# A change to a kernel

A Trainium2 kernel in raw Bass. Each change is traced through the code before it is run; then its result is given, and at the end why.

## The inputs

From the reference program:

~~~python
D_MODEL = 1024
BATCH = 1
SEQ = 512
DEPTH = 1
RET_HEADS = 4
RET_DK = 256
RET_DV = 512
RET_QK = RET_HEADS * RET_DK
RET_V = RET_HEADS * RET_DV
RET_CHUNK = 128
ROPE_BASE = 10000.0
LRU_WIDTH = 1536
LRU_BLOCKS = 8
LRU_BLOCK = LRU_WIDTH // LRU_BLOCKS
CONV_WIDTH = 4
LRU_C = 8.0
N_GROUPS = 4
EXPERTS_PER_GROUP = 8
N_EXPERTS = N_GROUPS * EXPERTS_PER_GROUP
TOP_K = 2
D_EXPERT = 512
MOE_ROWS = 128
IN_WIDTHS = (RET_QK, RET_QK, RET_V, RET_V, LRU_WIDTH, LRU_WIDTH, 2 * D_MODEL)
LN_EPS = 1e-5
DEEPNORM_ALPHA = (2.0 * DEPTH) ** 0.25
DEEPNORM_BETA = (8.0 * DEPTH) ** -0.25
kernel_name = 'hybrid_retention_rglru_hmoe_deepnorm'
~~~

The reference program's inputs, by name, type and shape:

~~~text
x: float32 [1, 512, 1024]
w_in: float32 [1, 1024, 11264]
b_merge: float32 [1, 2048]
conv_w: float32 [1, 4, 1536]
conv_b: float32 [1, 1536]
w_rg_r: float32 [1, 8, 192, 192]
b_rg_r: float32 [1, 1536]
w_rg_i: float32 [1, 8, 192, 192]
b_rg_i: float32 [1, 1536]
lru_lambda: float32 [1, 1536]
w_ret_o: float32 [1, 2048, 1024]
w_lru_o: float32 [1, 1536, 1024]
w_out: float32 [1, 1024, 1024]
ln1_g: float32 [1, 1024]
ln1_b: float32 [1, 1024]
w_group: float32 [1, 1024, 4]
b_group: float32 [1, 4]
w_exp_router: float32 [1, 1024, 32]
b_exp_router: float32 [1, 32]
w_e_gate: float32 [1, 32, 1024, 512]
w_e_up: float32 [1, 32, 1024, 512]
w_e_down: float32 [1, 32, 512, 1024]
ln2_g: float32 [1, 1024]
ln2_b: float32 [1, 1024]
~~~

## The kernel

This version passes the check below. Parts that the changes do not touch are left out, as marked.

~~~python
from contextlib import ExitStack
import numpy as np
import concourse.bass as bass
from concourse import mybir
F32 = mybir.dt.float32
F32R = mybir.dt.float32r
BF16 = mybir.dt.bfloat16
I32 = mybir.dt.int32
ALU = mybir.AluOpType
ACT = mybir.ActivationFunctionType
AX = mybir.AxisListType.X
ds = bass.ds
P = 128
TOKENS, D = 512, 1024
TT = TOKENS // P
KD = D // P
# ... lines 17 to 19 left out
GROUPS, PER_GROUP, EXPERTS, FE = 4, 8, 32, 512
# ... lines 21 to 27 left out
ROWS = 64
BLOCKS = TOKENS // ROWS
MAX_OVERFLOW = (2 * TOKENS) // ROWS - 1
LIST_COLS = BLOCKS * EXPERTS
OVER = (BLOCKS - 1) * EXPERTS
# ... lines 33 to 38 left out
U_QK0 = U_LO + 16
U_HEAD = U_QK0 + 4
U_LAST = U_HEAD + 48
U_GRET = U_LAST + 8
# ... lines 43 to 49 stand in the diff
    def __init__(self, base, j=0, i=0, per=0, ring=RING):
        assert per % ring == 0
        self.at = (base, i, per, ring)
        self.n = base + j + per * i
        self.j = j
        self.slot = (base + j) % ring
        self.fill = (base + j) // ring + (per // ring) * i + 1
    def ahead(self, d):
        base, i, per, ring = self.at
        return Unit(base, self.j + d, i, per, ring)
class Steps:
# ... lines 61 to 67 left out
    def enter(self, i, per):
        self.more, self.start, self.per = i * per, self.done, per
    def leave(self, times):
        assert self.done - self.start == self.per, (self.done - self.start, self.per)
        self.more, self.done = 0, self.start + self.per * times
def layer(nc, io, out):
    ctx = ExitStack()
    with ctx:
        BASE = 16896
        ctx.enter_context(nc.sbuf_tensor("fence", [P, 53000], F32))
        def at(name, kb, shape, dt=F32):
            return nc.alloc_sbuf_tensor_at(name, shape, dt, offset=BASE + int(kb * 1024))
# ... lines 80 to 82 left out
        xt_hi, xt_lo = at("xt_hi", 0, [P, KD, TOKENS], F32R), at("xt_lo", 16, [P, KD, TOKENS], F32R)
        raw = at("raw", 32, [P, RING, 1024])
        w_hi, w_lo = at("w_hi", 48, [P, RING, 1024], F32R), at("w_lo", 64, [P, RING, 1024], F32R)
        merge = at("merge", 80, [P, KD, TOKENS])
# ... lines 87 to 97 left out
        acc = at("acc", 96, [P, KD, TOKENS])
# ... lines 99 to 108 left out
        g_ret = at("g_ret", 176, [P, KD, TOKENS])
        mrg_hi, mrg_lo = at("mrg_hi", 160, [P, KD, TOKENS], F32R), at("mrg_lo", 176, [P, KD, TOKENS], F32R)
        wo_hi, wo_lo = at("wo_hi", 0, [P, KD, D], F32R), at("wo_lo", 128, [P, KD, D], F32R)
        ln1 = at("ln1", 32, [P, 2, D])
        x_res = at("x_res", 48, [P, TT, D])
# ... lines 114 to 120 stand in the diff
        silu, h_sb = at("silu", 144, [P, FE]), at("h_sb", 146, [P, FE])
        ht_hi, ht_lo = at("ht_hi", 148, [P, FE], F32R), at("ht_lo", 150, [P, FE], F32R)
        ln2 = at("ln2", 160, [P, 2, D])
        y_rows = at("y_rows", 80, [P, TT, 2 * D])
# ... lines 125 to 137 left out
        lists = small("lists", LIST_COLS, I32)
        cur_rate = small("cur_rate", 12)
        x_idx, y_idx = small("x_idx", 1, I32), small("y_idx", 1, I32)
        ovf_row = small("ovf_row", 2 * 16 + 1, I32)
# ... lines 142 to 148 left out
        w_rt = rt("w_rt", KD * 36)
        b_rt = rt("b_rt", 36)
        iota_g, iota_e = rt("iota_g", 4), rt("iota_e", 8)
        hot_g, hot_1, hot_2, e8 = rt("hot_g", 16), rt("hot_1", 32), rt("hot_2", 32), rt("e8", 32)
        slot_i, red, res = rt("slot_i", 32, I32), rt("red", 4), rt("res", 64)
        val = rt("val", 8, I32)
        assert rt_kb[0] <= 204.25
        ones_bf, tri_bf = at("ones_bf", 153.25, [P, P], BF16), at("tri_bf", 153.5, [P, P], BF16)
        masked, masked_e = at("masked", 154, [P, TT * 32]), at("masked_e", 159, [P, TT * 32])
        mem0, mem1 = at("mem0", 154.5, [P, TT * 32]), at("mem1", 155, [P, TT * 32])
        mem_bf = at("mem_bf", 155.5, [P, TT * 32], BF16)
        lists_x = at("lists_x", 170, [P, LIST_COLS], I32)
        over, over_r = at("over", 171, [P, OVER]), at("over_r", 172, [P, OVER])
        over_s, over_c = at("over_s", 173, [P, OVER]), at("over_c", 174, [P, OVER])
        ovf_col, part = at("ovf_col", 158, [P, 1]), at("part", 158.25, [P, 1])
        addr = at("addr", 158.5, [P, 8], I32)
        addr_f = at("addr_f", 158.75, [P, 16])
        x2_dram = nc.dram_tensor("x2_dram", [TOKENS, D], F32).ap()
        y_dram = nc.dram_tensor("y_dram", [2 * TOKENS, D], F32).ap()
        list_dram = nc.dram_tensor("list_dram", [ROWS * LIST_COLS, 1], I32).ap()
        loaded = [sem(f"weights_loaded{k}") for k in range(RING)]
        hi_done, split_done, units_done = sem("hi_done"), sem("split_done"), sem("units_done")
        vec_in, x_in, vec_turned, vec_ready = sem("vec_in"), [sem(f"x_in{t}") for t in range(TT)], sem("vec_turned"), sem("vec_ready")
# ... lines 172 to 183 left out
        gret_ok, acc_ok, merged, mrg_hi_ok, mrg_split = sem("gret_ok"), sem("acc_ok"), sem("merged"), sem("mrg_hi_ok"), sem("mrg_split")
        ln1_in, res_in = sem("ln1_in"), sem("res_in")
        proj_ok, z_ok, x2_var, x2_std, x2_ok = (sem(n) for n in ("proj_ok", "z_ok", "x2_var", "x2_std", "x2_ok"))
        x2_turned, x2t_ok, routed, x2_stored = sem("x2_turned"), sem("x2t_ok"), sem("routed"), sem("x2_stored")
# ... lines 188 to 191 left out
        m_loaded = [sem(f"m_loaded{k}") for k in range(MRING)]
        m_hi_ok, m_split_ok, m_done = sem("m_hi_ok"), sem("m_split_ok"), sem("m_done")
        xg_in, xe_turned, xe_hi_ok, xe_split = sem("xg_in"), sem("xe_turned"), sem("xe_hi_ok"), sem("xe_split")
        m_silu, h_ok, h_turned, ht_hi_ok, ht_split = sem("m_silu"), sem("h_ok"), sem("h_turned"), sem("ht_hi_ok"), sem("ht_split")
        y_ok, y_sent, y_free, marks, lists_x_ok = sem("y_ok"), sem("y_sent"), sem("y_free"), sem("marks"), sem("lists_x_ok")
# ... lines 197 to 202 left out
        w_gate = io["w_e_gate"][0].rearrange("e (k p) n -> p e k n", p=P)
        w_up = io["w_e_up"][0].rearrange("e (k p) n -> p e k n", p=P)
# ... lines 205 to 211 left out
        def _(sp):
            def load(u, dst_cols, src, k):
                sp.wait_ge(split_done, u.n + 1)
                dst = raw[:, u.slot, 0:dst_cols].rearrange("p (k n) -> p k n", k=k)
                sp.dma_start(dst, src).then_inc(loaded[u.slot], 16)
            def load_cols(u, col):
                load(u, 1024, w_in[:, :, ds(col, P)] if not isinstance(col, int) else w_in[:, :, col:col + P], KD)
            vectors = [("conv_w", V_CONV_W, 48), ("conv_b", V_CONV_B, 12), ("b_rg_r", V_BR, 12),
                       ("b_rg_i", V_BI, 12), ("lru_lambda", V_LAM, 12), ("b_merge", V_MERGE, 16)]
            for name, r, n in vectors:
                src = io[name][0]
                src = src.rearrange("k (t p) -> (k t) p", p=P) if name == "conv_w" else src.rearrange("(t p) -> t p", p=P)
                sp.dma_start(vec_rows[r:r + n, :], src).then_inc(vec_in, 16)
            def load_gates(s):
                sp.wait_ge(rg_split, s + 1)
                for g, w in enumerate((io["w_rg_r"][0], io["w_rg_i"][0])):
                    a = w[ds(2 * s, 1)].rearrange("a i o -> (a i) o")
                    b = w[ds(2 * s + 1, 1)].rearrange("a i o -> (a i) o")
# ... lines 230 to 234 left out
            with sp.Fori(0, 2) as i:
# ... lines 236 to 243 left out
            for k in range(KD):
                load_cols(Unit(U_GREC, k), OFF_MERGE + D + P * k)
            with sp.Fori(0, 4) as i:
                for cc in range(2):
                    for part_k in range(2):
                        load(Unit(U_LO, 2 * cc + part_k, i, 4), 768, w_lru[:, 6 * part_k:6 * part_k + 6, ds(i * 256 + cc * P, P)], 6)
# ... lines 250 to 252 left out
            def load_vg(h, u):
                for j in range(4):
                    load(u.ahead(j), 1024, w_in[:, 2 * j:2 * j + 2, ds(h * DV + OFF_V, DV)] if not isinstance(h, int)
# ... lines 256 to 258 left out
            def load_ret(h, u):
                for j in range(4):
                    rows = w_ret[:, ds(4 * h, 4), 256 * j:256 * j + 256] if not isinstance(h, int) else w_ret[:, 4 * h:4 * h + 4, 256 * j:256 * j + 256]
# ... lines 262 to 267 left out
            w_rt_v = w_rt[:, :].rearrange("p (k n) -> p k n", k=KD)
# ... lines 269 to 273 left out
            with sp.Fori(0, HEADS - 1) as h:
# ... lines 275 to 278 left out
            for k in range(KD):
                load_cols(Unit(U_GRET, k), OFF_MERGE + P * k)
            load_ret(HEADS - 1, Unit(U_RET3))
            for k in range(KD):
                u = Unit(U_OUT, k)
                sp.wait_ge(split_done, u.n + 1)
                sp.dma_start(raw[:, u.slot, :], w_out[k]).then_inc(loaded[u.slot], 16)
# ... lines 286 to 288 left out
            sp.dma_start(ln1[:, 1, :], row(io["ln1_b"])).then_inc(ln1_in, 16)
            sp.dma_start(x_res[:, :, :], io["x"][0].rearrange("(t p) d -> p t d", p=P)).then_inc(res_in, 16)
            sp.wait_ge(mrg_split, KD)
# ... lines 292 to 298 stand in the diff
                for half in range(2):
                    load_m(u.ahead(half), expert(w, e, 4 * half, 4 * half + 4))
            def load_gate_up(e, u):
                load_half(w_gate, e, u)
                load_half(w_up, e, u.ahead(2))
            def load_down(e, u):
                for half in range(2):
# ... lines 306 to 334 stand in the diff
            for t in range(TT):
                sp.wait_ge(f_ok, t + 1)
                sp.dma_start(out_view[t], x2[:, t, :]).then_inc(stored, 16)
            sp.wait_ge(stored, 16 * TT)
        @block.gpsimd
        def _(pool):
            steps = Steps(pool, pool_steps)
# ... lines 342 to 348 left out
            pool.dma_start(list_dram.rearrange("(p n) a -> p (n a)", p=P), lists[:, 0:ROWS * LIST_COLS // P]).then_inc(list_empty, 16)
            pool.wait_ge(ret_out, 8 * HEADS)
            for k in range(KD):
                pool.wait_ge(gret_ok, k + 1)
                steps(pool.tensor_tensor(acc[:, k, :], acc[:, k, :], g_ret[:, k, :], ALU.mult))
                steps.wait()
# ... lines 355 to 358 left out
            pool.iota(part[:, :], pattern=[[1, 1]], base=0, channel_multiplier=1, allow_small_or_imprecise_dtypes=True)
            pool.iota(over_c[:, :], pattern=[[1, OVER]], base=EXPERTS, channel_multiplier=0, allow_small_or_imprecise_dtypes=True)
            pool.iota(val[:, :], pattern=[[2 * P, TT], [1, 2]], base=0, channel_multiplier=2)
            pool.memset(xg[:, :], 0.0)
            pool.memset(ones_bf[:, :], 1.0).then_inc(pads_ok, 1)
            pool.wait_ge(pads_ok, 2)
            pool.affine_select(out=tri_bf[:, :], in_=ones_bf[:, :], compare_op=ALU.is_gt, fill=0.0, base=0,
# ... lines 366 to 369 left out
            for n in range(8):
                pool.indirect_dma_start(list_dram, bass.IndirectOffsetOnAxis(ap=addr[:, n:n + 1], axis=0), val[:, n:n + 1], None).then_inc(scattered, 16)
            def gather(col):
                steps(pool.tensor_copy(x_idx[0:ROWS, :], lists_x[0:ROWS, ds(col, 1)] if not isinstance(col, int) else lists_x[0:ROWS, col:col + 1]))
                steps.wait()
                pool.sem_inc(marks, 1)
                pool.indirect_dma_start(xg[0:ROWS, :], None, x2_dram, bass.IndirectOffsetOnAxis(ap=x_idx[0:ROWS, :], axis=0),
                                        bounds_check=last_x, oob_is_err=False).then_inc(xg_in, 16)
            def scatter(col):
                steps(pool.tensor_copy(y_idx[0:ROWS, :], lists[0:ROWS, ds(col, 1)] if not isinstance(col, int) else lists[0:ROWS, col:col + 1]))
                steps.wait()
                pool.sem_inc(marks, 1)
                pool.indirect_dma_start(y_dram, bass.IndirectOffsetOnAxis(ap=y_idx[0:ROWS, :], axis=0), y_sb[0:ROWS, :], None,
                                        bounds_check=last_y, oob_is_err=False).then_inc(y_sent, 16)
            def send(s, col):
                pool.wait_ge(y_ok, s + 2)
                pool.sem_inc(marks, 1)
                scatter(col)
                pool.wait_ge(y_sent, 16 * s + 16)
                pool.sem_inc(y_free, 1)
            pool.sem_inc(y_free, 1)
            pool.wait_ge(lists_x_ok, 1)
            pool.wait_ge(x2_stored, 16 * TT)
            gather(0)
            pool.wait_ge(xe_turned, 1)
# ... lines 395 to 420 stand in the diff
            def copy(dst, src):
                return act.activation(dst, src, ACT.Copy)
            def split_hi(u):
                act.wait_ge(loaded[u.slot], 16 * u.fill)
                act.wait_ge(units_done, u.n + 1)
                copy(w_hi[:, u.slot, :], raw[:, u.slot, :]).then_inc(hi_done, 1)
            def done(u):
                act.wait_ge(units_done, u.n + 1 + RING)
            act.sem_inc(tanh_ok, 3)
            act.sem_inc(sqrt_ok, 3)
            act.sem_inc(decay_ok, 3)
            for t in range(TT):
                act.dma_start(x_rows[:, t, :], x_view[t]).then_inc(x_in[t], 16)
            for k in range(KD):
                act.wait_ge(xt_turned, k + 1)
                copy(xt_hi[:, k, :], bank[:, k, :]).then_inc(xt_hi_ok, 1)
# ... lines 437 to 456 left out
            def evict_u(s, b, j, u):
# ... lines 458 to 460 left out
                copy(u_ext[:, j, 3:3 + TOKENS], bank[:, j, :])
                act.activation(conv[:, j, :], bank[:, j, :], ACT.Identity, bias=cur_v[:, b, 4, j:j + 1],
                               scale=cur_v[:, b, 3, j:j + 1]).then_inc(u_out, 1)
            with act.Fori(0, 2) as i:
                for half in range(2):
# ... lines 466 to 471 left out
                    else:
                        with act.If(i > 0):
# ... lines 474 to 483 left out
                    copy(rg_hi[:, :, :], rg_raw[:, :, :]).then_inc(rg_hi_ok, 1)
                    for j in range(3):
                        act.wait_ge(conv_ok, 3 * s + j + 1)
                        copy(conv_hi[:, j, :], conv[:, j, :]).then_inc(conv_hi_ok, 1)
# ... lines 488 to 493 left out
            def grec(k):
                done(Unit(U_GREC, k))
                act.activation(merge[:, k, :], bank[:, 4 + k % 2, :], ACT.Sigmoid,
                               bias=vec[:, V_MERGE + KD + k:V_MERGE + KD + k + 1]).then_inc(grec_ok, 1)
# ... lines 498 to 509 left out
            def hi_qk(h, a, b):
                for x in range(a, b):
                    act.wait_ge(roped, 4 * h + x + 1)
                    act.wait_ge(scored, 4 * h + 4)
                    copy(qk_hi[:, x, :], rope_o[:, x, :]).then_inc(qk_hi_ok, 1)
            def hi_ret(h):
                for j in range(4):
                    act.wait_ge(retf_ok, 4 * h + j + 1)
                    act.wait_ge(pv_ok, 4 * h + 8)
                    copy(ret_hi[:, j, :], gated[:, j, :]).then_inc(ret_hi_ok, 1)
# ... lines 520 to 527 left out
            def act_vg(h, u):
# ... lines 529 to 532 left out
                for t in range(TT):
                    copy(v_hi[:, t, :], bank[:, 4 + t, :]).then_inc(v_hi_ok, 1)
                at_p = 0
                for k in range(TT):
                    w = TOKENS - k * P
                    act.wait_ge(masked_ok, 4 * h + k + 1)
                    copy(p_hi[:, at_p:at_p + w], p_f[:, at_p:at_p + w]).then_inc(p_hi_ok, 1)
# ... lines 540 to 552 left out
            with act.Fori(0, HEADS - 1) as h:
# ... lines 554 to 558 left out
            for k in range(KD):
# ... lines 560 to 566 left out
            def split_out_hi(n):
# ... lines 568 to 570 left out
                act.wait_ge(loaded[u.slot], 16 * u.fill)
                act.wait_ge(units_done, U_RET3 + RING)
                copy(wo_hi[:, n - U_OUT, :], raw[:, u.slot, :]).then_inc(hi_done, 1)
            nxt = U_RET3 + 3
            for j in range(4):
# ... lines 576 to 578 left out
                for k in (2 * j, 2 * j + 1):
# ... lines 580 to 582 left out
                    copy(mrg_hi[:, k, :], acc[:, k, :]).then_inc(mrg_hi_ok, 1)
            assert nxt == U_END
            def x2t_out(t):
                act.wait_ge(x2_turned, t + 1)
                if t >= 2:
                    act.wait_ge(routed, t - 1)
                if t == 0:
                    act.wait_ge(qk_split, 4 * HEADS)
                copy(x2_t[:, t % 2, :].rearrange("p (b n) -> p b n", b=2), bank[:, 4:6, :]).then_inc(x2t_ok, 1)
# ... lines 592 to 598 left out
            act.activation(res[:, 8:28], res[:, 8:28], ACT.Exp).then_inc(exp_ok, 1)
            act.wait_ge(x2_stored, 16 * TT)
            for t in range(TT):
                act.activation(x2[:, t, :], x2[:, t, :], ACT.Copy, scale=ALPHA).then_inc(x2a_ok, 1)
# ... lines 603 to 609 stand in the diff
                act.wait_ge(xe_turned, s + 1)
                copy(xe_hi[:, :, :].rearrange("p (b k) n -> p b (k n)", b=2), bank[:, 4:6, :]).then_inc(xe_hi_ok, 1)
            def ht_hi_part(s):
                act.wait_ge(h_turned, s + 1)
                copy(ht_hi[:, :], bank[:, 6, :]).then_inc(ht_hi_ok, 1)
            def silu_part(s, u):
                m_finished(u)
                act.activation(silu[:, :], bank[:, 0, :], ACT.Silu).then_inc(m_silu, 1)
            def y_out(s, u):
                m_finished(u)
                act.wait_ge(y_free, s + 1)
                copy(y_sb[:, :].rearrange("p (b n) -> p b n", b=2), bank[:, 2:4, :]).then_inc(y_ok, 1)
            u = Unit(0, ring=MRING)
            act.wait_ge(proj_ok, TT)
            act.wait_ge(consts_ok, 1)
            m_hi_part(u)
            m_hi_part(u.ahead(1))
            xe_hi_part(0)
            for j in range(4):
                if j == 2:
# ... lines 630 to 662 stand in the diff
        @block.vector
        def _(dve):
            step = Steps(dve, dve_steps)
            def tt(dst, a, b, op):
                return dve.tensor_tensor(dst, a, b, op)
            def sub(dst, a, b_r):
                return dve.tensor_tensor(dst, a, b_r.bitcast(F32), ALU.subtract)
            def split_lo(u):
                dve.wait_ge(hi_done, u.n + 1)
                sub(w_lo[:, u.slot, :], raw[:, u.slot, :], w_hi[:, u.slot, :]).then_inc(split_done, 1)
            def done(u):
                dve.wait_ge(units_done, u.n + 1 + RING)
            dve.sem_inc(split_done, RING)
            dve.sem_inc(rg_split, 1)
            dve.sem_inc(tail_ok, 3)
            dve.sem_inc(lru_split, 3)
            dve.sem_inc(lo_ok, 2)
            dve.sem_inc(ret_split, 4)
            dve.sem_inc(ret_out, 8)
            dve.sem_inc(m_split_ok, MRING)
            dve.wait_ge(vec_turned, 1)
            dve.tensor_copy(vec[:, :], bank[:, 7, 0:V_ROWS]).then_inc(vec_ready, 1)
            for k in range(KD):
                dve.wait_ge(xt_hi_ok, k + 1)
                sub(xt_lo[:, k, :], bank[:, k, :], xt_hi[:, k, :]).then_inc(xt_split, 1)
# ... lines 688 to 730 left out
            def lru_parts(s):
# ... lines 732 to 734 left out
                for j in range(3):
                    k = 3 * s + j
                    at_k = slice(k, k + 1) if isinstance(k, int) else ds(k, 1)
# ... lines 738 to 740 left out
                    sub(lo, s_t[:, j, :], h).then_inc(lru_split, 1)
# ... lines 742 to 750 left out
            def block_vectors(s, b):
# ... lines 752 to 754 left out
                dve.tensor_scalar(cur_v[:, b, :, :], vec_k[:, :, ds(3 * s, 3)], 1.0, None, ALU.mult).then_inc(cur_ok, 1)
            def lru_slots(i, half):
# ... lines 757 to 760 left out
                for j in range(3):
                    if half:
                        tail(s - 1, j)
                    else:
# ... lines 765 to 767 left out
                        with dve.Else():
                            dve.sem_inc(dve_steps, step.done - before)
# ... lines 770 to 776 left out
                sub(rg_lo[:, :, :], rg_raw[:, :, :], rg_hi[:, :, :]).then_inc(rg_split, 1)
                for j in range(3):
                    dve.wait_ge(conv_hi_ok, 3 * s + j + 1)
                    sub(conv_lo[:, j, :], conv[:, j, :], conv_hi[:, j, :]).then_inc(conv_split, 1)
# ... lines 781 to 784 left out
                else:
# ... lines 786 to 788 left out
                    with dve.Else():
                        dve.sem_inc(dve_steps, step.done - before)
# ... lines 791 to 802 left out
            dve.wait_ge(grec_ok, KD)
# ... lines 804 to 819 left out
            def lo_qk(h, a):
                for x in (a, a + 1):
                    dve.wait_ge(qk_hi_ok, 4 * h + x + 1)
                    sub(qk_lo[:, x, :], rope_o[:, x, :], qk_hi[:, x, :]).then_inc(qk_split, 1)
# ... lines 824 to 827 left out
            def lo_ret(h):
                for j in range(4):
                    dve.wait_ge(ret_hi_ok, 4 * h + j + 1)
                    sub(ret_lo[:, j, :], gated[:, j, :], ret_hi[:, j, :]).then_inc(ret_split, 1)
# ... lines 832 to 848 left out
            def dve_vg(h, u):
                for j in range(4):
                    split_lo(u.ahead(j + 3))
                for t in range(TT):
                    dve.wait_ge(v_hi_ok, 4 * h + t + 1)
                    sub(v_lo[:, t, :], bank[:, 4 + t, :], v_hi[:, t, :]).then_inc(v_split, 1)
# ... lines 855 to 862 left out
                for k, (a, b) in enumerate(spans):
                    dve.wait_ge(p_hi_ok, 4 * h + k + 1)
                    sub(p_lo[:, a:b], p_f[:, a:b], p_hi[:, a:b]).then_inc(p_split, 1)
# ... lines 866 to 870 left out
            def moments(parts, var, std, rstd, n):
# ... lines 872 to 874 left out
                dve.sem_inc(marks, 1)
# ... lines 876 to 905 left out
            def split_out_lo(n):
                u = Unit(n)
                dve.wait_ge(hi_done, n + 1)
                if n < U_OUT:
                    sub(w_lo[:, u.slot, :], raw[:, u.slot, :], w_hi[:, u.slot, :]).then_inc(split_done, 1)
                else:
                    sub(wo_lo[:, n - U_OUT, :], raw[:, u.slot, :], wo_hi[:, n - U_OUT, :]).then_inc(split_done, 1)
            nxt = U_RET3 + 3
            dve.wait_ge(gret_ok, KD)
            for j in range(4):
# ... lines 916 to 926 left out
                for k in pair:
                    dve.wait_ge(mrg_hi_ok, k + 1)
                    sub(mrg_lo[:, k, :], acc[:, k, :], mrg_hi[:, k, :]).then_inc(mrg_split, 1)
# ... lines 930 to 944 left out
            for t in range(TT):
                dve.wait_ge(proj_ok, t + 1)
                for half in range(2):
                    c0, c1 = 512 * half, 512 * half + 512
                    dve.scalar_tensor_tensor(x2[:, t, c0:c1], x_res[:, t, c0:c1], ALPHA, bank[:, 2 * (t % 2) + half, :],
                                             ALU.mult, ALU.add).then_inc(z_ok, 1)
                dve.wait_ge(z_ok, 2 * t + 2)
# ... lines 952 to 954 left out
            dve.wait_ge(routed, TT)
# ... lines 956 to 994 left out
            for t in range(TT):
                for mem, hot in ((mem0, hot_1), (mem1, hot_2)):
# ... lines 997 to 1000 left out
            tt(mem_bf[:, :], mem0[:, :], mem1[:, :], ALU.add).then_inc(members_ok, 1)
# ... lines 1002 to 1012 left out
            af = addr_f[:, :]
            m3 = masked[:, :].rearrange("p (t e) -> p t e", t=TT)
            me3 = masked_e[:, :].rearrange("p (t e) -> p t e", t=TT)
            exp_row = over_c[:, 0:32]
            slot = af[:, 0:8].rearrange("p (t k) -> p t k", k=2)
            eidx = af[:, 8:16].rearrange("p (t k) -> p t k", k=2)
            for k, mem in enumerate((mem0, mem1)):
                mm = mem[:, :].rearrange("p (t e) -> p t e", t=TT)
                step(tt(masked[:, :], mem[:, :], rank, ALU.mult))
                step(tt(me3, mm, exp_row.unsqueeze(1).to_broadcast([P, TT, 32]), ALU.mult))
                step.wait()
                step(dve.tensor_reduce(slot[:, :, k], m3, AX, ALU.add))
                step(dve.tensor_reduce(eidx[:, :, k], me3, AX, ALU.add))
                step.wait()
            rows_log, cols_log, exp_log = (n.bit_length() - 1 for n in (ROWS, LIST_COLS, EXPERTS))
# ... lines 1028 to 1035 left out
            dve.scalar_tensor_tensor(addr[:, :], af[:, 8:16], -float(EXPERTS), si, ALU.add, ALU.add).then_inc(addr_ok, 1)
            total = bank[:, 7, 128:160]
            for b in range(BLOCKS - 1):
                step(dve.tensor_scalar(over[:, 32 * b:32 * b + 32], total, float(ROWS * (b + 1)), None, ALU.is_gt))
            step.wait()
            step(dve.memset(over_s[:, :], 0.0))
            step.wait()
            step(dve.tensor_tensor_scan(over_r[:, :], over[:, :], over_s[:, :], 0.0, ALU.add, ALU.add))
            step.wait()
            step(dve.tensor_copy(ovf_row[:, 32:33], over_r[:, OVER - 1:OVER]))
            step(tt(over_s[:, :], over_r[:, :], over[:, :], ALU.subtract))
            step.wait()
            step(dve.scalar_tensor_tensor(over_s[:, :], over_s[:, :], part[:, :], over[:, :], ALU.is_equal, ALU.mult))
            step.wait()
            step(tt(over_s[:, :], over_s[:, :], over_c[:, :], ALU.mult))
            step.wait()
            dve.tensor_reduce(ovf_col[:, :], over_s[:, :], AX, ALU.add).then_inc(ovf_ok, 1)
            dve.wait_ge(ovf_turned, 1)
            step(dve.tensor_copy(ovf_row[0:1, 0:16], bank[0:1, 7, 256:272]))
            step.wait()
            dve.tensor_scalar(ovf_row[0:1, 16:32], ovf_row[0:1, 0:16], EXPERTS - 1, None, ALU.bitwise_and).then_inc(ovf_ready, 1)
            dve.wait_ge(lists_in, 16)
# ... lines 1058 to 1064 stand in the diff
                    xe_hi[:, :, :].rearrange("p (b k) n -> p b (k n)", b=2)).then_inc(xe_split, 1)
            def ht_lo_part(s):
                dve.wait_ge(ht_hi_ok, s + 1)
                sub(ht_lo[:, :], bank[:, 6, :], ht_hi[:, :]).then_inc(ht_split, 1)
            def h_part(s, u):
                dve.wait_ge(m_done, u.n + 1 + MSPLIT)
                dve.wait_ge(m_silu, s + 1)
                tt(h_sb[:, :], bank[:, 1, :], silu[:, :], ALU.mult).then_inc(h_ok, 1)
            u = Unit(0, ring=MRING)
            m_lo_part(u)
            m_lo_part(u.ahead(1))
            xe_lo_part(0)
            for j in range(4):
# ... lines 1078 to 1105 stand in the diff
                dve.wait_ge(rows_in[t], 16)
                for k in range(2):
                    step(dve.scalar_tensor_tensor(x2[:, t, :], y_rows[:, t, D * k:D * k + D], wts[:, 2 * t + k:2 * t + k + 1],
                                                  x2[:, t, :], ALU.mult, ALU.add))
# ... lines 1110 to 1112 left out
        def _(pe):
            def products(dst, pairs, first=True, last=True):
                n = len(pairs)
                for x, (sh, sl, mh, ml) in enumerate(pairs):
# ... lines 1117 to 1122 left out
            def cols_unit(u, b):
                ready(u)
                products(bank[:, b, :], [(w_hi[:, u.slot, P * k:P * k + P], w_lo[:, u.slot, P * k:P * k + P],
                                          xt_hi[:, k, :], xt_lo[:, k, :]) for k in range(KD)]).then_inc(units_done, 1)
            pe.sem_inc(units_done, RING)
            pe.sem_inc(rg_done, 6)
            pe.sem_inc(scored, 4)
            pe.sem_inc(pv_ok, 4)
            pe.sem_inc(turned, 4)
            pe.sem_inc(m_done, MSPLIT)
            pe.sem_inc(gates_ok, 6)
            pe.sem_inc(gelu_ok, 3)
            pe.sem_inc(normed_ok, 4)
            pe.sem_inc(y_ok, 1)
# ... lines 1137 to 1139 left out
            for k in range(KD):
# ... lines 1141 to 1147 left out
            pe.wait_ge(xt_split, KD)
            def rg_tiles(s):
# ... lines 1150 to 1152 left out
                for o, ins_t in enumerate(((0, 1), (0, 1, 2), (1, 2))):
# ... lines 1154 to 1161 left out
            with pe.Fori(0, 2) as i:
# ... lines 1163 to 1173 left out
            for k in range(KD):
# ... lines 1175 to 1181 left out
            with pe.Fori(0, 4) as i:
# ... lines 1183 to 1191 left out
            pe.wait_ge(grec_ok, KD)
# ... lines 1193 to 1205 left out
            def pe_vg(h, u):
                for m in range(4):
                    ready(u.ahead(m))
                    slot = u.ahead(m).slot
# ... lines 1210 to 1230 left out
            def pe_ret(h, u):
                pe.wait_ge(ret_split, 4 * h + 8)
                for j in range(4):
                    ready(u.ahead(j))
                    slot = u.ahead(j).slot
# ... lines 1236 to 1257 left out
            def turn_x2(t):
# ... lines 1259 to 1261 left out
                for k in range(KD):
                    last = pe.transpose(bank[:, 4 + k // 4, P * (k % 4):P * (k % 4) + P], x2[:, t, P * k:P * k + P], ident[:, :])
                last.then_inc(x2_turned, 1)
            def router(t):
                pe.wait_ge(x2t_ok, t + 1)
                pe.wait_ge(router_in, 64)
                for k in range(KD):
                    last = pe.matmul(bank[:, 6, 36 * t:36 * t + 36], x2_t[:, t % 2, P * k:P * k + P], w_rt[:, 36 * k:36 * k + 36],
                                     start=k == 0, stop=k == KD - 1)
                last.then_inc(routed, 1)
            pe.wait_ge(split_done, U_END + RING)
            pe.wait_ge(gret_ok, KD)
            for t in range(TT):
                if t >= 2:
                    pe.wait_ge(z_ok, 2 * t - 2)
                for k in range(KD):
                    if t == 0:
                        pe.wait_ge(mrg_split, k + 1)
                    for half in range(2):
                        last = products(bank[:, 2 * (t % 2) + half, :], [
                            (mrg_hi[:, k, P * t:P * t + P], mrg_lo[:, k, P * t:P * t + P],
                             wo_hi[:, k, 512 * half:512 * half + 512], wo_lo[:, k, 512 * half:512 * half + 512])], k == 0, k == KD - 1)
# ... lines 1284 to 1294 left out
            for t in range(TT + 1):
                dst = bank[:, 7, 32 * t:32 * t + 32]
                for k in range(min(t + 1, TT)):
                    last = pe.matmul(dst, tri_bf[:, :] if k == t else ones_bf[:, :], mem_bf[:, 32 * k:32 * k + 32],
# ... lines 1299 to 1301 left out
            pe.transpose(bank[0:1, 7, 256:256 + P], ovf_col[:, :], ident[:, :]).then_inc(ovf_turned, 1)
            def turn_x(s, ahead=0):
                pe.wait_ge(xg_in, 16 * s + 16 * (1 + ahead))
                if not (isinstance(s, int) and s == 0):
                    pe.wait_ge(xe_split, s)
                for k in range(KD):
                    last = pe.transpose(bank[:, 4 + k // 4, P * (k % 4):P * (k % 4) + P], xg[:, P * k:P * k + P], ident[:, :])
                last.then_inc(xe_turned, 1)
            def gate_up(s, u):
                pe.wait_ge(xe_split, s + 1)
                for b in range(2):
                    for half in range(2):
                        v = u.ahead(2 * b + half)
                        pe.wait_ge(m_split_ok, v.n + 1 + MRING)
                        sl = v.slot % MSPLIT
                        products(bank[:, b, :], [(xe_hi[:, 4 * half + k, :], xe_lo[:, 4 * half + k, :],
                                                  m_hi[:, sl, FE * k:FE * k + FE], m_lo[:, sl, FE * k:FE * k + FE]) for k in range(4)],
                                 half == 0, half == 1).then_inc(m_done, 1)
            def turn_h(s):
                pe.wait_ge(h_ok, s + 1)
                for k in range(4):
                    last = pe.transpose(bank[:, 6, P * k:P * k + P], h_sb[:, P * k:P * k + P], ident[:, :])
                last.then_inc(h_turned, 1)
            def down(s, u):
                pe.wait_ge(ht_split, s + 1)
                pe.wait_ge(y_ok, s + 1)
                for half in range(2):
                    v = u.ahead(half)
                    pe.wait_ge(m_split_ok, v.n + 1 + MRING)
                    sl = v.slot % MSPLIT
                    for b in range(2):
                        last = products(bank[:, 2 + b, :], [
                            (ht_hi[:, P * (2 * half + k):P * (2 * half + k) + P], ht_lo[:, P * (2 * half + k):P * (2 * half + k) + P],
                             m_hi[:, sl, 1024 * k + 512 * b:1024 * k + 512 * b + 512], m_lo[:, sl, 1024 * k + 512 * b:1024 * k + 512 * b + 512])
                            for k in range(2)], half == 0, half == 1)
                    last.then_inc(m_done, 1)
            turn_x(0)
# ... lines 1339 to 1360 stand in the diff
def _tables():
    half = DK // 2
    inv = np.float32(10000.0) ** (-np.arange(half, dtype=np.float32) / np.float32(half))
# ... lines 1364 to 1369 left out
def kernel(**inputs):
# ... lines 1371 to 1377 left out
    for name, value in given.items():
        a = np.ascontiguousarray(value)
        arrays[f"in_{name}_dram"] = a
        io[name] = nc.dram_tensor(f"in_{name}_dram", a.shape, mybir.dt.from_np(a.dtype), kind="ExternalInput").ap()
# ... lines 1382 to 1385 left out
~~~

## The check

Each version is built for the chip and then run in the instruction-level simulator with its race detector on. The run must end, and the outputs must be finite and agree with the reference within bounds. A version can fail by a data race, a semaphore race, a deadlock, NaN or inf, wrong values, a read of memory that it has not written, or a refusal by the build. The simulator fills memory that was never written with NaN and refuses most reads of bytes that still belong to an earlier tile.

## Change 1, to the kernel above

~~~diff
--- before.py
+++ after.py
@@ -43,7 +43,8 @@
 U_RET3 = U_GRET + 8
 U_OUT = U_RET3 + 4
 U_END = U_OUT + 8
-MRING, MSPLIT = 6, 3
+MRING, MSPLIT = 12, 3
+PAIRS = (EXPERTS - 1) // 2
 M_LAST = 4 + 6 * (EXPERTS - 1)
 M_END = M_LAST + 2
 class Unit:
@@ -114,7 +115,7 @@
         x2 = at("x2", 64, [P, TT, D])
         x2_t = at("x2_t", 192, [P, 2, D])
         m_hi, m_lo = at("m_hi", 0, [P, MSPLIT, 2048], F32R), at("m_lo", 24, [P, MSPLIT, 2048], F32R)
-        m_raw = at("m_raw", 80, [P, MRING, 2048])
+        m_raw = [at(f"m_raw{n}", kb, [P, 2048]) for n, kb in enumerate((80, 88, 96, 104, 112, 120, 176, 184, 48, 56, 32, 40))]
         xe_hi, xe_lo = at("xe_hi", 128, [P, KD, P], F32R), at("xe_lo", 132, [P, KD, P], F32R)
         xg = at("xg", 136, [P, D])
         y_sb = at("y_sb", 140, [P, D])
@@ -292,7 +293,7 @@
             def load_m(u, src):
                 sp.wait_ge(m_split_ok, u.n + 1)
                 k = 4 if src.shape[-1] == FE else 2
-                sp.dma_start(m_raw[:, u.slot, :].rearrange("p (k n) -> p k n", k=k), src).then_inc(m_loaded[u.slot], 16)
+                sp.dma_start(m_raw[u.slot][:, :].rearrange("p (k n) -> p k n", k=k), src).then_inc(m_loaded[u.slot], 16)
             def expert(w, e, k0, k1):
                 return w[:, ds(e, 1), k0:k1, :].rearrange("p e k n -> p (e k) n")
             def load_half(w, e, u):
@@ -306,29 +307,42 @@
                     load_m(u.ahead(half), expert(w_down, e, 2 * half, 2 * half + 2))
             load_gate_up(0, Unit(0, ring=MRING))
             load_half(w_gate, 1, Unit(4, ring=MRING))
-            for t in range(TT):
+            def store_x2(t):
                 sp.wait_ge(x2_ok, t + 1)
                 sp.dma_start(x2_dram[t * P:(t + 1) * P, :], x2[:, t, :]).then_inc(x2_stored, 16)
-            sp.wait_ge(mrg_split, KD)
+            for t in range(TT - 2):
+                store_x2(t)
             sp.wait_ge(proj_ok, TT)
+            load_half(w_up, 1, Unit(6, ring=MRING))
+            store_x2(TT - 2)
+            sp.wait_ge(z_ok, 2 * TT)
+            load_down(0, Unit(8, ring=MRING))
+            store_x2(TT - 1)
+            load_half(w_gate, 2, Unit(10, ring=MRING))
             sp.dma_start(ln2[:, 0, :], row(io["ln2_g"])).then_inc(ln2_in, 16)
             sp.dma_start(ln2[:, 1, :], row(io["ln2_b"])).then_inc(ln2_in, 16)
             sp.wait_ge(scattered, 16 * 8)
             sp.dma_start(lists[0:ROWS, :], list_dram.rearrange("(p n) a -> p (n a)", p=ROWS)).then_inc(lists_in, 16)
-            with sp.Fori(0, EXPERTS - 2) as i:
-                load_half(w_up, i + 1, Unit(4, 2, i, 6, MRING))
-                load_down(i, Unit(4, 4, i, 6, MRING))
-                load_half(w_gate, i + 2, Unit(4, 6, i, 6, MRING))
+            def load_next(e, u):
+                load_half(w_up, e + 1, u)
+                load_down(e, u.ahead(2))
+                load_half(w_gate, e + 2, u.ahead(4))
+            with sp.Fori(0, PAIRS - 1) as i:
+                for b in range(2):
+                    load_next(2 * i + (1 + b), Unit(12 + 6 * b, 0, i, 12, MRING))
+            load_next(EXPERTS - 3, Unit(M_LAST - 10, ring=MRING))
             load_half(w_up, EXPERTS - 1, Unit(M_LAST - 4, ring=MRING))
             load_down(EXPERTS - 2, Unit(M_LAST - 2, ring=MRING))
             load_down(EXPERTS - 1, Unit(M_LAST, ring=MRING))
             sp.wait_ge(ovf_ready, 1)
             n_over = sp.value_load(ovf_row[0:1, 32:33], min_val=0, max_val=MAX_OVERFLOW)
-            with sp.Fori(0, MAX_OVERFLOW) as j:
-                with sp.If(n_over > j):
-                    e = sp.value_load(ovf_row[0:1, ds(j + 16, 1)], min_val=0, max_val=EXPERTS - 1)
-                    load_gate_up(e, Unit(M_END, 0, j, 6, MRING))
-                    load_down(e, Unit(M_END, 4, j, 6, MRING))
+            with sp.Fori(0, (MAX_OVERFLOW + 1) // 2) as i:
+                for b in range(2):
+                    j = 2 * i + b
+                    with sp.If(n_over > j):
+                        e = sp.value_load(ovf_row[0:1, ds(j + 16, 1)], min_val=0, max_val=EXPERTS - 1)
+                        load_gate_up(e, Unit(M_END + 6 * b, 0, i, 12, MRING))
+                        load_down(e, Unit(M_END + 6 * b, 4, i, 12, MRING))
             sp.wait_ge(moe_done, 1)
             for t in range(TT):
                 sp.dma_start(y_rows[:, t, :], y_dram[2 * P * t:2 * P * (t + 1), :].rearrange("(p k) d -> p (k d)", k=2)).then_inc(rows_in[t], 16)
@@ -395,26 +409,32 @@
             gather(1)
             pool.wait_ge(xe_turned, 2)
             gather(2)
-            with pool.Fori(0, EXPERTS - 1) as i:
-                steps.enter(i, 2)
-                pool.wait_ge(xe_turned, i + 3)
+            def rows_next(e):
+                pool.wait_ge(xe_turned, e + 3)
                 pool.sem_inc(marks, 1)
-                gather(i + 3)
-                send(i, i)
-                steps.leave(EXPERTS - 1)
+                gather(e + 3)
+                send(e, e)
+            with pool.Fori(0, PAIRS) as i:
+                steps.enter(i, 4)
+                for b in range(2):
+                    rows_next(2 * i + b)
+                steps.leave(PAIRS)
+            rows_next(EXPERTS - 2)
             send(EXPERTS - 1, EXPERTS - 1)
             pool.wait_ge(ovf_ready, 1)
             n_over = pool.value_load(ovf_row[0:1, 32:33], min_val=0, max_val=MAX_OVERFLOW)
-            with pool.Fori(0, MAX_OVERFLOW) as j:
-                steps.enter(j, 2)
-                with pool.If(n_over > j):
-                    col = pool.value_load(ovf_row[0:1, ds(j, 1)], min_val=0, max_val=LIST_COLS - 1)
-                    pool.wait_ge(xe_turned, j + (EXPERTS + 1))
-                    pool.wait_ge(xg_in, 16 * j + 16 * (EXPERTS + 2))
-                    pool.sem_inc(marks, 1)
-                    gather(col)
-                    send(j + EXPERTS, col)
-                steps.leave(MAX_OVERFLOW)
+            with pool.Fori(0, (MAX_OVERFLOW + 1) // 2) as i:
+                steps.enter(i, 4)
+                for b in range(2):
+                    j = 2 * i + b
+                    with pool.If(n_over > j):
+                        col = pool.value_load(ovf_row[0:1, ds(j, 1)], min_val=0, max_val=LIST_COLS - 1)
+                        pool.wait_ge(xe_turned, j + (EXPERTS + 1))
+                        pool.wait_ge(xg_in, 16 * j + 16 * (EXPERTS + 2))
+                        pool.sem_inc(marks, 1)
+                        gather(col)
+                        send(j + EXPERTS, col)
+                steps.leave((MAX_OVERFLOW + 1) // 2)
             pool.sem_inc(moe_done, 1)
         @block.scalar
         def _(act):
@@ -603,7 +623,7 @@
             def m_hi_part(u):
                 act.wait_ge(m_loaded[u.slot], 16 * u.fill)
                 act.wait_ge(m_done, u.n + 1)
-                copy(m_hi[:, u.slot % MSPLIT, :], m_raw[:, u.slot, :]).then_inc(m_hi_ok, 1)
+                copy(m_hi[:, u.slot % MSPLIT, :], m_raw[u.slot][:, :]).then_inc(m_hi_ok, 1)
             def m_finished(u):
                 act.wait_ge(m_done, u.n + 1 + MSPLIT)
             def xe_hi_part(s):
@@ -630,33 +650,38 @@
                     silu_part(0, u.ahead(1))
                 m_hi_part(u.ahead(j + 2))
             xe_hi_part(1)
-            with act.Fori(0, EXPERTS - 1) as i:
-                u = Unit(4, 0, i, 6, MRING)
+            def act_next(e, u):
                 m_hi_part(u.ahead(2))
-                ht_hi_part(i)
+                ht_hi_part(e)
                 m_hi_part(u.ahead(3))
                 m_hi_part(u.ahead(4))
-                silu_part(i + 1, u.ahead(1))
+                silu_part(e + 1, u.ahead(1))
                 m_hi_part(u.ahead(5))
                 m_hi_part(u.ahead(6))
-                xe_hi_part(i + 2)
+                xe_hi_part(e + 2)
                 m_hi_part(u.ahead(7))
-                y_out(i, u.ahead(5))
+                y_out(e, u.ahead(5))
+            with act.Fori(0, PAIRS) as i:
+                for b in range(2):
+                    act_next(2 * i + b, Unit(4 + 6 * b, 0, i, 12, MRING))
+            act_next(EXPERTS - 2, Unit(4 + 12 * PAIRS, ring=MRING))
             ht_hi_part(EXPERTS - 1)
             y_out(EXPERTS - 1, Unit(M_LAST, 1, ring=MRING))
             act.wait_ge(ovf_ready, 1)
             n_over = act.value_load(ovf_row[0:1, 32:33], min_val=0, max_val=MAX_OVERFLOW)
-            with act.Fori(0, MAX_OVERFLOW) as j:
-                with act.If(n_over > j):
-                    u = Unit(M_END, 0, j, 6, MRING)
-                    xe_hi_part(j + (EXPERTS + 1))
-                    for k in range(4):
-                        m_hi_part(u.ahead(k))
-                    silu_part(j + EXPERTS, u.ahead(1))
-                    ht_hi_part(j + EXPERTS)
-                    m_hi_part(u.ahead(4))
-                    m_hi_part(u.ahead(5))
-                    y_out(j + EXPERTS, u.ahead(5))
+            with act.Fori(0, (MAX_OVERFLOW + 1) // 2) as i:
+                for b in range(2):
+                    j = 2 * i + b
+                    with act.If(n_over > j):
+                        u = Unit(M_END + 6 * b, 0, i, 12, MRING)
+                        xe_hi_part(j + (EXPERTS + 1))
+                        for k in range(4):
+                            m_hi_part(u.ahead(k))
+                        silu_part(j + EXPERTS, u.ahead(1))
+                        ht_hi_part(j + EXPERTS)
+                        m_hi_part(u.ahead(4))
+                        m_hi_part(u.ahead(5))
+                        y_out(j + EXPERTS, u.ahead(5))
             for t in range(TT):
                 act.wait_ge(f_var, t + 1)
                 act.activation(scale_v[:, 0:1], mv[:, 1:2], ACT.Sqrt).then_inc(f_std, 1)
@@ -1058,7 +1083,7 @@
             dve.tensor_scalar(lists_x[0:ROWS, :], lists[0:ROWS, :], 1, None, ALU.logical_shift_right).then_inc(lists_x_ok, 1)
             def m_lo_part(u):
                 dve.wait_ge(m_hi_ok, u.n + 1)
-                sub(m_lo[:, u.slot % MSPLIT, :], m_raw[:, u.slot, :], m_hi[:, u.slot % MSPLIT, :]).then_inc(m_split_ok, 1)
+                sub(m_lo[:, u.slot % MSPLIT, :], m_raw[u.slot][:, :], m_hi[:, u.slot % MSPLIT, :]).then_inc(m_split_ok, 1)
             def xe_lo_part(s):
                 dve.wait_ge(xe_hi_ok, s + 1)
                 sub(xe_lo[:, :, :].rearrange("p (b k) n -> p b (k n)", b=2), bank[:, 4:6, :],
@@ -1078,28 +1103,33 @@
                 m_lo_part(u.ahead(j + 2))
             h_part(0, u.ahead(3))
             xe_lo_part(1)
-            with dve.Fori(0, EXPERTS - 1) as i:
-                u = Unit(4, 0, i, 6, MRING)
+            def dve_next(e, u):
                 m_lo_part(u.ahead(2))
-                ht_lo_part(i)
+                ht_lo_part(e)
                 for j in range(3, 6):
                     m_lo_part(u.ahead(j))
-                h_part(i + 1, u.ahead(3))
+                h_part(e + 1, u.ahead(3))
                 m_lo_part(u.ahead(6))
-                xe_lo_part(i + 2)
+                xe_lo_part(e + 2)
                 m_lo_part(u.ahead(7))
+            with dve.Fori(0, PAIRS) as i:
+                for b in range(2):
+                    dve_next(2 * i + b, Unit(4 + 6 * b, 0, i, 12, MRING))
+            dve_next(EXPERTS - 2, Unit(4 + 12 * PAIRS, ring=MRING))
             ht_lo_part(EXPERTS - 1)
             n_over = dve.value_load(ovf_row[0:1, 32:33], min_val=0, max_val=MAX_OVERFLOW)
-            with dve.Fori(0, MAX_OVERFLOW) as j:
-                with dve.If(n_over > j):
-                    u = Unit(M_END, 0, j, 6, MRING)
-                    xe_lo_part(j + (EXPERTS + 1))
-                    for k in range(4):
-                        m_lo_part(u.ahead(k))
-                    h_part(j + EXPERTS, u.ahead(3))
-                    ht_lo_part(j + EXPERTS)
-                    m_lo_part(u.ahead(4))
-                    m_lo_part(u.ahead(5))
+            with dve.Fori(0, (MAX_OVERFLOW + 1) // 2) as i:
+                for b in range(2):
+                    j = 2 * i + b
+                    with dve.If(n_over > j):
+                        u = Unit(M_END + 6 * b, 0, i, 12, MRING)
+                        xe_lo_part(j + (EXPERTS + 1))
+                        for k in range(4):
+                            m_lo_part(u.ahead(k))
+                        h_part(j + EXPERTS, u.ahead(3))
+                        ht_lo_part(j + EXPERTS)
+                        m_lo_part(u.ahead(4))
+                        m_lo_part(u.ahead(5))
             dve.wait_ge(x2a_ok, TT)
             dve.wait_ge(ln2_in, 32)
             for t in range(TT):
@@ -1339,22 +1369,27 @@
             gate_up(0, Unit(0, ring=MRING))
             turn_x(1)
             turn_h(0)
-            with pe.Fori(0, EXPERTS - 1) as i:
-                u = Unit(4, 0, i, 6, MRING)
-                gate_up(i + 1, u)
-                turn_x(i + 2)
-                down(i, u.ahead(4))
-                turn_h(i + 1)
+            def pe_next(e, u):
+                gate_up(e + 1, u)
+                turn_x(e + 2)
+                down(e, u.ahead(4))
+                turn_h(e + 1)
+            with pe.Fori(0, PAIRS) as i:
+                for b in range(2):
+                    pe_next(2 * i + b, Unit(4 + 6 * b, 0, i, 12, MRING))
+            pe_next(EXPERTS - 2, Unit(4 + 12 * PAIRS, ring=MRING))
             down(EXPERTS - 1, Unit(M_LAST, ring=MRING))
             pe.wait_ge(ovf_ready, 1)
             n_over = pe.value_load(ovf_row[0:1, 32:33], min_val=0, max_val=MAX_OVERFLOW)
-            with pe.Fori(0, MAX_OVERFLOW) as j:
-                with pe.If(n_over > j):
-                    u = Unit(M_END, 0, j, 6, MRING)
-                    turn_x(j + (EXPERTS + 1), 1)
-                    gate_up(j + EXPERTS + 1, u)
-                    turn_h(j + EXPERTS)
-                    down(j + EXPERTS, u.ahead(4))
+            with pe.Fori(0, (MAX_OVERFLOW + 1) // 2) as i:
+                for b in range(2):
+                    j = 2 * i + b
+                    with pe.If(n_over > j):
+                        u = Unit(M_END + 6 * b, 0, i, 12, MRING)
+                        turn_x(j + (EXPERTS + 1), 1)
+                        gate_up(j + EXPERTS + 1, u)
+                        turn_h(j + EXPERTS)
+                        down(j + EXPERTS, u.ahead(4))
 _INS = ['x', 'w_in', 'b_merge', 'conv_w', 'conv_b', 'w_rg_r', 'b_rg_r', 'w_rg_i', 'b_rg_i', 'lru_lambda', 'w_ret_o',
         'w_lru_o', 'w_out', 'ln1_g', 'ln1_b', 'w_group', 'b_group', 'w_exp_router', 'b_exp_router', 'w_e_gate',
         'w_e_up', 'w_e_down', 'ln2_g', 'ln2_b']
~~~

### Trace

1. The diff, in order.
   - Constants: `MRING` goes from 6 to 12, `PAIRS` = 15 is new, and `MSPLIT` stays 3.
   - `m_raw` becomes 12 separate [P, 2048] F32 tensors at 80, 88, 96, 104, 112, 120, 176, 184, 48, 56, 32 and 40 KiB.
   - SP: `load_m` indexes the list. Units 6 to 11 are loaded early, 6 to 9 between `store_x2` calls and 10 and 11 after the last one, with waits on `proj_ok` and `z_ok`. The main loop takes two experts a trip, and so does the overflow loop.
   - Pool: `rows_next` in pairs, `steps.enter(i, 4)`, one peeled call, paired overflow.
   - Act, vector and PE: the same pairing, with `Unit(4 + 6 * b, 0, i, 12, MRING)`, a peeled call for expert step 30, and paired overflow.
   - Semaphores involved: `m_loaded` (now 12), `m_split_ok` (preset 12), `m_hi_ok`, `m_done`, `y_ok`, `xe_*` and `steps`.

2. Unit numbering. `M_LAST` = 4 + 6·31 = 190 and `M_END` = 192 = 16·12. SP issues gate and up of expert 0 (units 0 to 3), gate 1 (4, 5), up 1 (6, 7), down 0 (8, 9), gate 2 (10, 11).
   - `load_next(1)` starts at unit 12: up 2 at 12, 13, down 1 at 14, 15, gate 3 at 16, 17. A middle trip, i = 7, b = 0, has e = 15 and base 12 + 84 = 96. The last trip, i = 13, b = 1, has e = 28 and base 18 + 156 = 174, ending at 179.
   - The peeled `load_next(29)` starts at `M_LAST - 10` = 180. Up 31 is at 186, down 30 at 188 and down 31 at 190. No gap appears.
   - Consumers: step e uses base 4 + 6e. Gate e+1 is at 4 + 6e, up at 6 + 6e, down e at 8 + 6e. For e = 30 the base is 184 = 4 + 12·15, as the peeled calls pass. The numbering agrees.

3. Slots and fills. `Unit.__init__` asserts `per % ring == 0`; per is 0 or 12 with ring 12, so it holds. For unit 18 (base 18, i = 0) the slot is 6 and the fill 2, the second load of slot 6. For base 4, j = 8, i = 1, n is 24, slot 0, fill (12 // 12) + 1 + 1 = 3, the third load of slot 0. The semaphore target is 48, as three loads give. The split slot is `u.slot % MSPLIT`; 12 is a multiple of 3, so it equals n % 3.

4. Steps and overflow. Each `rows_next` makes one step in `gather` and one in `scatter`, so 4 per pair satisfies the assertion in `leave`. `MAX_OVERFLOW` is 1024 // 64 − 1 = 15, and the paired loop reaches j = 15, where `n_over > 15` cannot hold. Experts of overflow load at 192 + 6j, since `M_END + 6 * b` with i·12 gives that. This closes.

5. Does the `m_split_ok` gate still protect raw slots? `load_m` waits for `u.n + 1`, with 12 preset by `dve.sem_inc(m_split_ok, MRING)`. Unit 12 needs 13, meaning that unit 0 is split: right for reuse of slot 0. Units 0 to 11 need at most 12, so they pass on the preset alone. First use of each slot's bytes is thus guarded only by the other waits around it.

6. The new homes, first use. Slots 6 and 7 cover 176 to 192 KiB, formerly `g_ret` and `mrg_lo`. `mrg_lo` is read by the projection matmuls, and `sp.wait_ge(proj_ok, TT)` precedes the load. Slots 8 and 9 cover 48 to 64, the bytes of `x_res`. Its reads are the `scalar_tensor_tensor` instructions that increment `z_ok`, and `sp.wait_ge(z_ok, 2 * TT)` precedes `load_down(0, ...)`. Both close on those waits.

7. Slots 10 and 11 cover 32 to 48. `ln1` is [P, 2, 1024] F32 at 32, so 8 KiB, 32 to 40. The load of unit 10 follows `store_x2(TT - 1)`, which waits for `x2_ok` 4; the deciding layer-norm lines are left out, but that wait is aimed at them. Which other tensors lie in 32 to 48 during the expert phase?

8. The line beside the changed one answers:
   `m_hi, m_lo = at("m_hi", 0, [P, MSPLIT, 2048], F32R), at("m_lo", 24, [P, MSPLIT, 2048], F32R)`.
   One split slot is 2048·4 = 8192 bytes = 8 KiB. `m_hi` covers 0 to 24. `m_lo` covers 24 to 48: slot 0 at 24 to 32, slot 1 at 32 to 40, slot 2 at 40 to 48. Hence `m_raw10` is byte for byte `m_lo` slot 1, and `m_raw11` is `m_lo` slot 2. `at` gives explicit offsets, and the passing code overlays buffers freely, so nothing printed suggests that placement itself is refused.

9. Are the two uses perhaps separated in time? SP starts the DMA of unit 10 into 32 to 40 after `x2_ok` reaches 4; its `m_split_ok` wait, 11, is met by the preset. Its completion increments `m_loaded[10]`, which only `m_hi_part` of unit 10 awaits.
   - On the vector engine, `m_lo_part(u.ahead(1))` is unit 1, split slot 1. It executes `sub(m_lo[:, 1, :], m_raw[1], m_hi[:, 1, :])` after `m_hi_ok` 2, and `m_hi_part` of unit 1 waits `m_loaded[1]` and `m_done` 2, neither of which depends on unit 10.
   - SP later issues the `lists` load whose `lists_in` the vector engine awaits first; that orders the issue of unit 10, and whether it also shows its landing is not traced here: the Trainium skill's DMA page says that completion is not FIFO per issuing engine.
   So, unless `lists_in` shows that landing, the DMA write of unit 10 and the vector write of unit 1's low part hit the same 8 KiB with nothing between them. On the same condition unit 11 and unit 2 (split slot 2) do so on 40 to 48.

10. Consequences beyond the first pair. PE reads `m_lo` slot 1 for unit 1 in `gate_up(0, ...)`, on the same condition also unordered with that DMA. If the DMA lands early, units 1, 4 and 7 write low parts over the raw weights of unit 10 before `m_hi_part` of unit 10 copies them: wrong values too. In the steady loop the clash recurs: unit 22 refills slot 10 once `m_split_ok` reaches 23, which says unit 10 is split, yet unit 10's own low part was written into slot 10 % 3 = 1, the very same bytes, and PE may still be reading it. The load waits for no `m_done`.

11. Remaining places. `copy` and `sub` keep their operand shapes, [P, 2048] against [P, 2048]. The removed second `sp.wait_ge(mrg_split, KD)` is implied by the one earlier in the SP stream. The `y_rows` load into 80 to 112 follows `moe_done`. No wait is found that cannot be met, so no hang precedes the clash.

12. Weighing: the numbering, fills and step counts hold, and slots 6 to 9 are guarded. The overlap of `m_raw10` and `m_raw11` with `m_lo` slots 1 and 2 is fixed by addresses and is present on every schedule. If `lists_in` does not show unit 10's landing, it first shows as the unordered DMA write of unit 10 against the vector write and PE read of `m_lo` slot 1. Wrong values would follow, but the race detector should speak first. The forecast is a data race.

Verdict before the run: it fails with a data race (chance of passing: 3 in 100).

### Result

The version read memory that it had not written, or went out of bounds.

~~~text
RuntimeError: Attempt to read data for sbuf tensor m_raw10_109 (id: 67) accessed memory that's potentially conflicting with
  - m_lo_98 (line 80, 
~~~

## Trying a fix

Step 8 found it: `m_raw10_109` at 32 KiB is `m_lo` slot 1, the message's `m_lo_98`; slot 11 at 40 matches split slot 2. The message is cut after "line 80,". Both slots need other homes: `x2_t` after routing, and `ln2`'s bytes with `ln2` loaded later.

~~~diff
--- before.py
+++ after.py
@@ -116,5 +116,5 @@
         x2_t = at("x2_t", 192, [P, 2, D])
         m_hi, m_lo = at("m_hi", 0, [P, MSPLIT, 2048], F32R), at("m_lo", 24, [P, MSPLIT, 2048], F32R)
-        m_raw = [at(f"m_raw{n}", kb, [P, 2048]) for n, kb in enumerate((80, 88, 96, 104, 112, 120, 176, 184, 48, 56, 32, 40))]
+        m_raw = [at(f"m_raw{n}", kb, [P, 2048]) for n, kb in enumerate((80, 88, 96, 104, 112, 120, 176, 184, 48, 56, 192, 160))]
         xe_hi, xe_lo = at("xe_hi", 128, [P, KD, P], F32R), at("xe_lo", 132, [P, KD, P], F32R)
         xg = at("xg", 136, [P, D])
@@ -319,7 +319,6 @@
             load_down(0, Unit(8, ring=MRING))
             store_x2(TT - 1)
+            sp.wait_ge(routed, TT)
             load_half(w_gate, 2, Unit(10, ring=MRING))
-            sp.dma_start(ln2[:, 0, :], row(io["ln2_g"])).then_inc(ln2_in, 16)
-            sp.dma_start(ln2[:, 1, :], row(io["ln2_b"])).then_inc(ln2_in, 16)
             sp.wait_ge(scattered, 16 * 8)
             sp.dma_start(lists[0:ROWS, :], list_dram.rearrange("(p n) a -> p (n a)", p=ROWS)).then_inc(lists_in, 16)
@@ -345,4 +344,6 @@
                         load_down(e, Unit(M_END + 6 * b, 4, i, 12, MRING))
             sp.wait_ge(moe_done, 1)
+            sp.dma_start(ln2[:, 0, :], row(io["ln2_g"])).then_inc(ln2_in, 16)
+            sp.dma_start(ln2[:, 1, :], row(io["ln2_b"])).then_inc(ln2_in, 16)
             for t in range(TT):
                 sp.dma_start(y_rows[:, t, :], y_dram[2 * P * t:2 * P * (t + 1), :].rearrange("(p k) d -> p (k d)", k=2)).then_inc(rows_in[t], 16)
~~~

Slot 10 takes 192 to 200, whose last printed reads precede `routed` 4; slot 11 takes 160 to 168, free after `proj_ok`. `ln2` now loads after `moe_done`, which follows every split through `y_ok` and `m_done`. Routing needs no later SP load, so the new wait should be met. The risk is a left-out tensor in 192 to 200, or a second fault at slots 6 to 9 that the overlap hid. Chance of passing: 80 in 100.

The patched version passed the check.

The run confirms that the new homes and the new load order pass; it tests neither move alone, and the patched version was not run on a chip. The patch cures the overlap and keeps twelve slots and paired trips. It gives up loading `ln2` beside the experts. Units 10 and 11 now wait for routing, though by the printed lines unit 11's own bytes at 160 to 168 need only `proj_ok`, which comes earlier.

## Why change 1 failed

The rule comes from the code and the check's text: most reads under the first name of bytes that another tensor's name has rewritten are refused until the bytes are written under the first name again. In the passing kernel before the change, raw data sat at 80–128, clear of `m_lo`. The results on a chip would be harmed too: unit 10, once its load has landed early, would be split from overwritten weights. The wrong values on a chip are not run.

The trace in hindsight. Step 8 found the overlap and step 10 the decisive event, "units 1, 4 and 7 write low parts over the raw weights of unit 10 before `m_hi_part` of unit 10 copies them", but filed it as wrong values. Step 12 then assumed "the race detector should speak first", on the pairs of steps 9 and 10 being unordered, which had not been shown.

The check's text says that most reads of bytes that still belong to an earlier tile are refused, so that copy should have been tested against this rule. `act.wait_ge(m_done, u.n + 1)` for unit 10 needs 11, which with the preset of 3 means that unit 7 is done. The copy was thus bound to follow that `m_lo` write. It is likely the refused read; the instruction itself is not printed.

The pairs in steps 9 and 10, a DMA write against a vector write and against a PE read, are not reported in the message shown. Why the detector stayed silent up to this read is not printed. The later clash of unit 22 in step 10 comes from the same overlap, and the patched version does not have it.

To carry over. When buffers get new hand-written offsets, compute each one's byte range against its neighbours that are live at the same time. Where two overlap, ask whether the first event is a read of bytes last written under the other name before forecasting a race.
